# Transformer block: two half feed-forwards, self-attention with pooling, cross-attention, RMS norms

A Trainium2 kernel in Tile, and a series of changes to it. Each change is traced through the code, then its result is given.

The kernel runs one block on 256 tokens of width 1024. Each product with a streamed weight tile sums three float32r terms from high and low parts of weights and activations, in PSUM or, in `wide_chunk`, with the last addition on VectorE. Weights arrive as a packed stream of 128 x 128 tiles in units of eight; `get` loads and splits units ahead of their use and runs the deferred steps. ScalarE writes high parts, squares, table functions and copies out of PSUM, VectorE writes low parts and residual sums, and GpSimd does the pooling windows in SBUF. The PSUM pools `pacc` with six slots and `psm` with two hold the accumulators; the framework derives waits from the recorded reads and writes of each tile and hands a slot on after its last access.

## The inputs

The reference program's inputs, by name, type and shape:

~~~text
x: float32 [1, 256, 1024]
mem: float32 [1, 256, 1024]
ffn1_pre_g: float32 [1, 1024]
ffn1_w_gate: float32 [1, 1024, 2816]
ffn1_w_up: float32 [1, 1024, 2816]
ffn1_w_down: float32 [1, 2816, 1024]
ffn1_post_g: float32 [1, 1024]
mix_pre_g: float32 [1, 1024]
w_in: float32 [1, 1024, 2048]
pool_w: float32 [1, 4, 128, 128]
pool_scale: float32 [1, 512]
w_out: float32 [1, 1024, 1024]
mix_post_g: float32 [1, 1024]
xa_pre_g: float32 [1, 1024]
mem_g: float32 [1, 1024]
xa_wq: float32 [1, 1024, 1024]
xa_wkv: float32 [1, 1024, 2048]
xa_wo: float32 [1, 1024, 1024]
xa_post_g: float32 [1, 1024]
ffn2_pre_g: float32 [1, 1024]
ffn2_w_gate: float32 [1, 1024, 2816]
ffn2_w_up: float32 [1, 1024, 2816]
ffn2_w_down: float32 [1, 2816, 1024]
ffn2_post_g: float32 [1, 1024]
~~~

## The kernel

This version passes the check below. Parts that the changes do not touch are left out, as marked.

~~~python
import numpy as np
import concourse.bass as bass
import concourse.bacc as bacc
import concourse.tile as tile
from concourse import mybir
from concourse.bass_utils import run_bass_kernel_spmd
F32 = mybir.dt.float32
F32R = mybir.dt.float32r
AF = mybir.ActivationFunctionType
ALU = mybir.AluOpType
AX = mybir.AxisListType
PSUM = bass.MemoryType.PSUM
P = 128
D = 1024
S = 256
ND = D // P
NF = 2816 // P
HEADS = 8
XH = 4
WINDOWS = (2, 4, 8, 16)
EPS = 1e-6
NEG = -1e30
PAD = 16
UNIT = 8
LEAD = 4
LATE = 3
LAG = 4
GAINS = ("ffn1_pre_g", "mix_pre_g", "xa_pre_g", "mem_g", "ffn2_pre_g", "pool_scale")
POSTS = ("ffn1_post_g", "mix_post_g", "xa_post_g", "ffn2_post_g")
class Program:
    def __init__(self):
        self.steps, self.tiles = [], []
    def add(self, run, tiles=()):
        self.steps.append(run)
        self.tiles.extend(tiles)
class Weights:
    def __init__(self, nc, pools, dram, tiles):
        self.nc, self.pools, self.dram = nc, pools, dram
        self.tiles = tiles
# ... lines 40 to 44 left out
    def _load(self, u, n=2):
# ... lines 46 to 48 left out
        t = self.pools["raw"].tile([P, 2, UNIT * P], F32, name="wraw")
# ... lines 50 to 52 left out
    def _make(self, u, engine=None):
        self._load(u)
        raw = self.raw[u]
        hi = self.pools["hi"].tile([P, UNIT * P], F32R, name="whi")
        lo = self.pools["lo"].tile([P, UNIT * P], F32R, name="wlo")
# ... lines 58 to 63 left out
    def open_in_parts(self, n_units, load, split):
        h = UNIT * P // 2
        steps = []
        for u in range(n_units):
            if u % 2 == 0:
                pair = self.pools["raw"].tile([P, 2, UNIT * P], F32, name="wraw")
            raw = pair[:, u % 2, :]
            hi = self.pools["hi"].tile([P, UNIT * P], F32R, name="whi")
            lo = self.pools["lo"].tile([P, UNIT * P], F32R, name="wlo")
            for i in range(2):
                n = 2 if u == i == 0 else 1
                parts = [slice(i * h + j * h // n, i * h + (j + 1) * h // n) for j in range(n)]
                load(2 * u + i)
                for s in parts:
                    self.nc.sync.dma_start(raw[:, s], self.dram[u, :, s])
                steps.append((raw, hi, lo, parts))
            self.raw[u], self.split[u] = raw, (hi, lo)
        self.made = n_units
        self._load(n_units, 1)
        self._load(n_units + 1, 1)
        for c, (raw, hi, lo, parts) in enumerate(steps):
            hi_x, lo_x = split(c)
            hi_x()
            for s in parts:
                self.nc.scalar.copy(hi[:, s], raw[:, s])
            lo_x()
            for s in parts:
                self.nc.vector.tensor_tensor(lo[:, s], raw[:, s], hi[:, s].bitcast(F32), op=ALU.subtract)
    def ahead(self, n):
        while self.made <= min((self.pos - 1) // UNIT + n, self.n_units - 1):
            self._make(self.made)
            self.made += 1
    def defer(self, run):
        self.later.append(run)
    def flush(self):
        while self.later:
            self.later.pop(0)()
    def get(self, n=1):
        u, i = divmod(self.pos, UNIT)
        if i == 0:
            ahead, engine = self.pace.pop(0) if self.pace else (LEAD, None)
            while self.made <= min(u + ahead, self.n_units - 1):
                self._make(self.made, engine)
                self.made += 1
            now, self.later = self.later, []
            for run in now:
                run()
        self.pos += n
        assert i + n <= UNIT
        hi, lo = self.split[u]
        s = slice(i * P, (i + n) * P)
        return hi[:, s], lo[:, s]
def build(nc, io, tiles_only=False):
    pr = Program()
    st = {}
    def small(name="sm"):
        return st["psm"].tile([P, 512], F32, name=name, tag="sm")
    def accum():
        return st["pacc"].tile([P, 512], F32, name="acc")
    def tmp(shape, name, **kw):
        return st["tmp"].tile(shape, F32, name=name, **kw)
    def keep(shape, name):
        return st["keep"].tile(shape, F32, name=name)
    def xsplit():
        return st["xs"].tile([P, ND, 2 * S], F32R, name="xs")
    def gain(name, c):
        j = GAINS.index(name) * ND + c
        return st["gain"][:, j:j + 1]
    def half_gain(c):
        return st["half"][:, c:c + 1]
    def defer(run):
        st["w"].defer(run)
    def table(func):
        pr.add(lambda: st["tc"].keep_in_program_order(nc.scalar.preload_act_table(func)))
    def product(o, w, X, first, last):
        hi, lo = w
        nc.tensor.matmul(o, lo, X[:, :S], start=first, stop=False, skip_group_check=True)
        nc.tensor.matmul(o, hi, X[:, :S], start=False, stop=False, skip_group_check=True)
        nc.tensor.matmul(o, hi, X[:, S:], start=False, stop=last, skip_group_check=True)
    def halves(ps):
        return [ps[:, :S], ps[:, S:]]
    def split_hi(X, k, src, g):
        nc.scalar.activation(X[:, k, :S], src, AF.Copy, scale=g)
    def split_lo(X, k, src, g):
        nc.vector.scalar_tensor_tensor(X[:, k, S:], src, g, X[:, k, :S].bitcast(F32),
                                       op0=ALU.mult, op1=ALU.subtract)
    def split_plain(X, k, src, eng=nc and nc.vector):
        nc.scalar.copy(X[:, k, :S], src)
        eng.tensor_tensor(X[:, k, S:], src, X[:, k, :S].bitcast(F32), op=ALU.subtract)
    def chunk(name, X, nk, col, evac, alloc=accum):
        def run():
            ps = alloc()[:, :S]
            for k in range(nk):
                product(ps, st["w"].get(), st[X][:, k, :], k == 0, k == nk - 1)
            evac(ps)
        pr.add(run, [(name, k * P, col) for k in range(nk)])
    def wide(ps, ws, Xs, first, last):
        for i, (hi, lo) in enumerate(ws):
            nc.tensor.matmul(ps[:, S:], lo, Xs[i][:, :S], start=first and i == 0, stop=False, skip_group_check=True)
        for i, (hi, lo) in enumerate(ws):
            nc.tensor.matmul(ps, hi, Xs[i], start=False, stop=last and i == 1, skip_group_check=True)
    def wide_chunk(X, ps, o):
        for k in range(0, ND, 2):
            wide(ps, [st["w"].get() for _ in range(2)], [st[X][:, k + i, :] for i in range(2)], k == 0, k == ND - 2)
        c = tmp([P, S], "cmb")
        nc.scalar.copy(c, ps[:, S:])
        nc.vector.tensor_tensor(o, ps[:, :S], c, op=ALU.add)
    def wide_pair(name, X, cols, done, between=None):
        box = []
        def half(s):
            def run():
                if s == 0:
                    box.append(tmp([P, 2 * S], "wide", bufs=1))
                wide_chunk(X, accum(), box[0][:, s * S:(s + 1) * S])
                if s:
                    done(box[0])
            return run
        for s in range(2):
            pr.add(half(s), [(name, k * P, cols[s]) for k in range(ND)])
            if between and not s:
                between()
    def pair(name, X, cols, done, between=None, alloc=accum):
        names = [name] * 2 if isinstance(name, str) else name
        box = []
        def half(s):
            def run():
                if s == 0:
                    box.append(alloc())
                for k in range(ND):
                    product(halves(box[0])[s], st["w"].get(), st[X][:, k, :], s == k == 0, k == ND - 1)
                if s:
                    done(box[0])
            return run
        for s in range(2):
            pr.add(half(s), [(names[s], k * P, cols[s]) for k in range(ND)])
            if between and not s:
                between()
    def group(name, X, cols, done, before=None, hi_first=False):
        def run():
            ps = [accum() for _ in range(2)]
            o = [h for p in ps for h in halves(p)]
            def by_lo(ws, k, first):
                for i, (hi, lo) in enumerate(ws):
                    nc.tensor.matmul(o[i], lo, st[X][:, k, :S], start=first and i % 2 == 0,
                                     stop=k == ND - 1 and hi_first, skip_group_check=True)
            def by_hi(ws, k, first):
                for i, (hi, lo) in enumerate(ws):
                    nc.tensor.matmul(o[i], hi, st[X][:, k, :S], start=first and i % 2 == 0,
                                     stop=False, skip_group_check=True)
                    nc.tensor.matmul(o[i], hi, st[X][:, k, S:], start=False,
                                     stop=k == ND - 1 and not hi_first, skip_group_check=True)
            steps = (by_hi, by_lo) if hi_first else (by_lo, by_hi)
            for k in range(ND):
                if before:
                    before(k)
                ws = [st["w"].get() for _ in cols]
                for i, by in enumerate(steps):
                    by(ws, k, k == i == 0)
            done(ps)
        names = [name] * len(cols) if isinstance(name, str) else name
        pr.add(run, [(n, k * P, c) for k in range(ND) for n, c in zip(names, cols)])
    def rows(name, X, c0, done):
        box = []
        def step(q):
            def run():
                if q == 0:
                    box.extend([accum(), accum()])
                for k in (2 * q, 2 * q + 1):
                    hi, lo = st["w"].get(4)
                    for t in range(2):
                        a = st[X][:, k, t * P:(t + 1) * P]
                        b = st[X][:, k, S + t * P:S + (t + 1) * P]
                        nc.tensor.matmul(box[t], a, hi, start=k == 0, stop=False)
                        nc.tensor.matmul(box[t], a, lo, start=False, stop=False)
                        nc.tensor.matmul(box[t], b, hi, start=False, stop=k == ND - 1)
                if q == 3:
                    done(box)
            return run
        return [(step(q), [(name, k * P, c0 + c * P) for k in (2 * q, 2 * q + 1) for c in range(4)])
                for q in range(4)]
    def sums_root(sums, name):
        s = tmp([P, 2], "rs")
        nc.vector.tensor_reduce(s, sums, axis=AX.X, op=ALU.add)
        inverse_root(s, name)
    def inverse_root(sums, name):
        s = tmp([P, 2], "rt")
        nc.scalar.activation(s, sums, AF.Sqrt, bias=st["eps"], scale=1.0 / D)
        r = st["r" + name] = keep([P, 2], "rc" + name)
        nc.vector.reciprocal(r, s)
    def rms_spread(name):
        pb = small("pb")
        r = st["r" + name]
        for t in range(2):
            nc.tensor.matmul(pb[:, t * P:(t + 1) * P], r[:, t:t + 1].to_broadcast([P, P]), st["ident"],
                             start=True, stop=True)
        return pb
    def row_product(X, acc, k, first, last, t, d, w):
        a = X[:, k, t * P:(t + 1) * P]
        b = X[:, k, S + t * P:S + (t + 1) * P]
# ... lines 263 to 267 left out
    HALVES = [slice(0, 512), slice(512, 1024)]
    def row_acc():
        st["acc"] = [[accum() for _ in HALVES] for _ in range(2)]
    def row_step(X, k, first):
        w = st["w"].get(UNIT)
        for t in range(2):
            for d in HALVES:
                row_product(X, st["acc"], k, first, False, t, d, w)
    def row_sums(parts, ks, ws, t, factor, later=None, between={}):
        ys = st["ys"]
        s = tmp([P, 8], "fs")
        last = len(HALVES) - 1
        for i, d in enumerate(HALVES):
            for j, (k, w) in enumerate(zip(ks, ws)):
                row_product(parts(k), st["acc"], 0, False, j == len(ks) - 1, t, d, w)
                if (i, j) in between:
                    between[i, j]()
            a = st["acc"][t][i]
            q = tmp([P, 512], "q")
            nc.scalar.activation(q, a, AF.Square, accum_out=s[:, i:i + 1])
            def scaled(a=a, d=d):
                nc.vector.scalar_tensor_tensor(ys[:, t, d], a, factor, st["post"][:, d], op0=ALU.mult, op1=ALU.mult)
            if i == last and later is not None:
                later.append(scaled)
            else:
                scaled()
            if i == 0:
                nc.vector.tensor_scalar(s[:, 4:5], s[:, 0:1], 1.0 / D, EPS, op0=ALU.mult, op1=ALU.add)
        return s, last
    def row_root(sums, between=None):
        s, last = sums
        nc.scalar.activation(s[:, 5:6], s[:, last:last + 1], AF.Sqrt, bias=s[:, 4:5], scale=1.0 / D)
        if between:
            between()
        nc.vector.reciprocal(s[:, 6:7], s[:, 5:6])
        return s[:, 6:7]
    def quarter(i):
        return slice(i * S, (i + 1) * S)
    def row_add(t, d, r):
        x = st["xt"][:, t, d]
        nc.vector.scalar_tensor_tensor(x, st["ys"][:, t, d], r, x, op0=ALU.mult, op1=ALU.add)
    def x_turn(t, chunks, alloc):
        ps = alloc()
        for i, c in enumerate(chunks):
            nc.tensor.transpose(ps[:, i * P:(i + 1) * P], st["xt"][:, t, c * P:(c + 1) * P], st["ident"])
            st["turned", t, c] = ps[:, i * P:(i + 1) * P]
    def x_root():
        sums_root(st["xsum"], "x")
    def x_spread():
        pb = rms_spread("x")
        rB = st["rBx"] = keep([P, S], "rBx")
        nc.scalar.copy(rB, pb[:, :S])
    def post_load(i):
        st["post"] = keep([P, D], "post")
        sp(st["post"], io["post"][i:i + 1, :].to_broadcast([P, D]))
    def row_end(parts, ks, weights, factor, nxt, pre, fillers):
        box = {}
        def x_hi(t, c):
            nc.scalar.activation(st[nxt][:, c, t * P:(t + 1) * P], st["turned", t, c], AF.Copy, scale=gain(pre, c))
        def x_lo(t, c):
            X = st[nxt]
            nc.vector.scalar_tensor_tensor(X[:, c, S + t * P:S + (t + 1) * P], st["turned", t, c], gain(pre, c),
                                           X[:, c, t * P:(t + 1) * P].bitcast(F32), op0=ALU.mult, op1=ALU.subtract)
        def products():
            st["w"].pace = [(LEAD, None)] * (LATE - 1)
            if fillers:
                st["w"].pace += [(LEAD - 1, None)] * 5
            ws = [st["w"].get(UNIT) for _ in ks]
            st["w"].flush()
            st["ys"] = keep([P, 2, D], "y")
            r = row_root(row_sums(parts, ks, ws, 0, factor))
            st[nxt] = xsplit()
            st["xsum"] = tmp([P, 2, 2], "xsum")
            for d in HALVES:
                row_add(0, d, r)
            box["later"] = []
            between = {} if fillers else {(1, i): lambda i=i: turn_first(i) for i in range(2)}
            box["sums"] = row_sums(parts, ks, ws, 1, factor, box["later"], between)
            if fillers:
                for i in range(2):
                    x_turn(0, range(4 * i, 4 * i + 4), small)
        def turn_first(i):
            x_turn(0, range(4 * i, 4 * i + 4), small)
            if i == 0:
                for c in range(3):
                    x_hi(0, c)
        def middle():
            if fillers:
                r = row_root(box["sums"])
                for c in range(ND):
                    x_hi(0, c)
                for i in range(2):
                    row_add(1, quarter(i), r)
                box["later"][0]()
                for i in range(2, 4):
                    row_add(1, quarter(i), r)
                for c in range(ND):
                    x_lo(0, c)
                return
            for c in range(4):
                x_lo(0, c) if c < 3 else (x_hi(0, c), x_lo(0, c))
            box["r"] = row_root(box["sums"])
        def turned(i):
            def run():
                cs = range(4 * i, 4 * i + 4)
                x_turn(1, cs, accum)
                for c in cs:
                    x_hi(1, c)
                for c in cs:
                    x_lo(1, c)
            return run
        def before(j):
            if j == 1:
                k_flush()
            if j in (2, 4, 6, 7):
                rows_square(st["xt"], st["xsum"], {2: 0, 4: 1, 6: 2, 7: 3}[j])
        def early(k):
            r = box["r"]
            if k == 0:
                for c in range(4, ND):
# ... lines 388 to 404 left out
        def late(k):
# ... lines 406 to 413 left out
            if k == 2:
                x_root()
            if k in (1, 3, 5):
                st["w"].ahead(k // 2 + 1)
        pr.add(products, weights)
        pr.add(middle)
        for i, f in enumerate(fillers):
            pr.add(*f)
            pr.add(turned(i))
        return before if fillers else (early, late)
    def start():
        X = st["xs_ffn1"] = xsplit()
        st["xf"] = keep([P, ND, S], "y")
        nc.scalar.dma_start(st["gain"], io["gain"])
        nc.gpsimd.memset(st["eps"], EPS)
        nc.gpsimd.memset(st["one"], 1.0)
        nc.scalar.preload_act_table(AF.Sqrt)
        nc.scalar.dma_start(st["xf"][:, 1:3, :], io["x"][:, 1:3, :])
        warm = tmp([P, S], "cmb")
        nc.vector.memset(warm, 0.0)
        ps = small("warm")
        for _ in range(10):
            nc.tensor.matmul(ps[:, :P], warm[:, :P], warm[:, :P], start=True, stop=True)
        def load(c):
            s = {0: slice(0, 1), 2: slice(3, 5), 4: slice(5, 8)}.get(c)
            if s:
                nc.sync.dma_start(st["xf"][:, s, :], io["x"][:, s, :])
        def split(c):
            g = gain("ffn1_pre_g", c)
            return lambda: split_hi(X, c, st["xf"][:, c, :], g), lambda: split_lo(X, c, st["xf"][:, c, :], g)
        st["w"].open_in_parts(ND // 2, load, split)
        nc.scalar.dma_start(st["const"][:, :P], io["const"][:, :P])
        for g, w in enumerate(WINDOWS):
            nc.vector.tensor_scalar(st["half"][:, g:g + 1], gain("pool_scale", g), 1.0 / w, None, op0=ALU.mult)
    def sp(out, src):
        dma = nc.sync.dma_start(out, src)
        if not st["fixed"]:
            st["tc"].keep_in_program_order(dma)
    def rows_square(src, sums, i):
        t, half = divmod(i, 2)
        q = tmp([P, 512], "q")
        nc.scalar.activation(q, src[:, t, half * 512:(half + 1) * 512], AF.Square,
                             accum_out=sums[:, t, half:half + 1])
    def x_squares():
        for i in range(2):
            x = st["xf"][:, 4 * i:4 * i + 4, :]
            nc.scalar.activation(x, x, AF.Square)
        n = ND
        while n > 1:
            n //= 2
            x = st["xf"][:, :n, :]
            nc.vector.tensor_tensor(x, x, st["xf"][:, n:2 * n, :], op=ALU.add)
    def x_sums():
        ps = small("sums")
        for t in range(2):
            nc.tensor.matmul(ps[:, t:t + 1], st["xf"][:, 0, t * P:(t + 1) * P], st["one"], start=True, stop=True)
        inverse_root(ps[:, :2], "x")
    def xt_load():
        sp(st["xt"], io["xt"])
    def mem_rows():
        m = st["m"] = keep([P, 2, D], "y")
        sp(m, io["memt"])
    def mem_squares():
        st["tc"].keep_in_program_order(nc.scalar.preload_act_table(AF.Sqrt))
        st["msum"] = tmp([P, 2, 2], "msum", bufs=1)
        for i in range(4):
            rows_square(st["m"], st["msum"], i)
        sums_root(st["msum"], "mem")
        st["tc"].keep_in_program_order(nc.scalar.preload_act_table(AF.Silu))
    def mem_spread():
        pb = rms_spread("mem")
        rB = st["rBmem"] = keep([P, S], "rBmem")
        nc.scalar.copy(rB, pb[:, :S])
    def mem_load():
        m = st["m"] = keep([P, ND, S], "y")
        sp(m, io["mem"])
        sp(st["poolw"], io["poolw"])
        sp(st["const"][:, P:], io["const"][:, P:])
        post_load(0)
    def mem_chunk(c):
        if c == 0:
            st["xs_mem"] = xsplit()
        t = tmp([P, S], "cmb")
        nc.vector.scalar_tensor_tensor(t, st["m"][:, c, :], gain("mem_g", c), st["rBmem"],
                                       op0=ALU.mult, op1=ALU.mult)
        split_plain(st["xs_mem"], c, t)
    def ffn(n, X, before, aside, last):
        wg, wu, wd = (f"ffn{n}_w_{s}" for s in ("gate", "up", "down"))
        def gate_up(f, done):
            box = []
            def half(s):
                def run():
                    ps = (accum, small)[s]()
                    if s == 0:
                        box.append(st["ffn"].tile([P, 2, S], F32, name="gu", bufs=6))
                    wide_chunk(X, ps, box[0][:, s, :])
                    if s:
                        done(box[0])
                return run
            return [(half(s), [(w, k * P, f * P) for k in range(ND)]) for s, w in enumerate((wg, wu))]
        def finish(f, t):
            src = t
            if f < 2:
                t = st["ffn"].tile([P, 2, S], F32, name="gu", bufs=6)
                src = src.rearrange("p (i s) -> p i s", i=2)
            nc.vector.tensor_tensor(t, src, st["rBx"][:, None, :].to_broadcast([P, 2, S]), op=ALU.mult)
            def rest():
                nc.scalar.activation(t[:, 0, :], t[:, 0, :], AF.Silu)
                nc.vector.tensor_tensor(t[:, 0, :], t[:, 0, :], t[:, 1, :], op=ALU.mult)
                h = st["h", f] = st["ffn"].tile([P, 1, 2 * S], F32R, name="h", bufs=LAG + 4)
                split_plain(h, 0, t[:, 0, :])
            defer(rest)
        early = []
        first = 3 if n == 1 else 2
        def opened():
            x_spread()
            for f, t in enumerate(early):
                finish(f + (2 if n == 2 else 0), t)
        def row_group(early, late):
            def run():
                st["w"].pace = [(3 - i, None) for i in range(4)]
                ws = [st["w"].get(4) for _ in range(ND)]
                ps = [accum() for _ in range(2)]
                for t, ahead in enumerate((early, late)):
                    for k, (hi, lo) in enumerate(ws):
                        ahead(k)
                        a = st[X][:, k, t * P:(t + 1) * P]
                        b = st[X][:, k, S + t * P:S + (t + 1) * P]
                        nc.tensor.matmul(ps[t], a, hi, start=k == 0, stop=False)
                        nc.tensor.matmul(ps[t], a, lo, start=False, stop=False)
                        nc.tensor.matmul(ps[t], b, hi, start=False, stop=k == ND - 1)
                st["rows"] = ps
                st["w"].pace = [(n, None) for n in (2, 2, 3, 3, 3)]
            pr.add(run, [(n, k * P, c * P) for k in range(ND) for n in (wg, wu) for c in range(2)])
        def row_h():
            st["hrow"] = []
            for t, ps in enumerate(st["rows"]):
                r = st["rx"][:, t:t + 1]
                g = st["ffn"].tile([P, S], F32, name="hrow", bufs=2)
# ... lines 553 to 555 left out
        def turn_h():
# ... lines 557 to 561 left out
            for c in range(2):
                h = st["h", c] = st["ffn"].tile([P, 1, 2 * S], F32R, name="h", bufs=LAG + 4)
                split_plain(h, 0, ps[:, c * S:(c + 1) * S])
        def down(k):
            if k == 0:
                pr.add(row_acc)
            pr.add(lambda: row_step(st["h", k], 0, k == 0), [(wd, k * P, c * P) for c in range(ND)])
# ... lines 569 to 575 left out
        for f in range(2, NF):
            gate, up = gate_up(f, early.append if f < first + 1 else lambda t, f=f: finish(f, t))
            pr.add(*gate)
            if f == 2 and n == 1:
                side(x_squares)
            if f == first and n == 1:
                side(x_sums)
            if f == first + 1:
                side(opened)
            if f == 5 and n == 2:
                side(turn_h)
            pr.add(*up)
            for run in aside.get(f, ()):
                pr.add(run)
            for k in {2: [], 3: [], 4: [], 5: [0], 6: [1, 2], 7: [3]}.get(f, [f - LAG]):
                down(k)
        down(NF - LATE - 1)
        ks = list(range(NF - LATE, NF))
        side(lambda: st["w"].defer(roots_next))
        return last(lambda k: st["h", k], ks, [(wd, k * P, c * P) for k in ks for c in range(ND)])
    def roots_next():
        load = nc.scalar.preload_act_table(AF.Sqrt)
        if not st["fixed"]:
            st["tc"].keep_in_program_order(load)
    def last_rows(parts, ks, weights):
        def run():
            ws = [st["w"].get(UNIT) for _ in ks]
            st["w"].flush()
            ys = st["ys"] = keep([P, 2, D], "y")
            xt = st["xt"]
            for t in range(2):
                o = io["out"][t * P:(t + 1) * P, :]
                later = [] if t else None
                s = row_sums(parts, ks, ws, t, 0.5, later)
                if t == 0:
                    r = row_root(s)
                    for i in range(4):
                        row_out(t, quarter(i), r)
                    for a, b in ((0, 512), (512, 1024)):
                        nc.sync.dma_start(o[:, a:b], ys[:, t, a:b])
                    continue
                turn = accum()
                nc.tensor.matmul(turn[:, :P], st["ident"], xt[:, t, :P], start=True, stop=False,
                                 skip_group_check=True)
                r = row_root(s, later[0])
                diag = tmp([P, P], "diag", bufs=1)
                nc.scalar.activation(diag, st["ident"], AF.Copy, scale=r)
                nc.tensor.matmul(turn[:, :P], diag, ys[:, t, :P], start=False, stop=True,
                                 skip_group_check=True)
                for d in (slice(512, 1024), slice(P, 512)):
                    row_out(t, d, r)
                nc.scalar.copy(ys[:, t, :P], turn[:, :P])
                nc.sync.dma_start(o[:, 512:], ys[:, t, 512:])
                nc.scalar.dma_start(o[:, :P], ys[:, t, :P])
                nc.sync.dma_start(o[:, P:512], ys[:, t, P:512])
        pr.add(run, weights)
    def row_out(t, d, r):
        o = st["ys"][:, t, d]
        nc.vector.scalar_tensor_tensor(o, o, r, st["xt"][:, t, d], op0=ALU.mult, op1=ALU.add)
    def self_scores(c, alloc):
        ps = [alloc(), alloc()]
        for lo, n, m in ((P, S, 0), (0, P, S)):
            for h in range(2):
                o = 64 * h
                q, k = st["qk"][o:o + 64, c, lo:lo + P], st["qk"][o:o + 64, 4 + c, :n]
                nc.tensor.matmul(ps[h][:, m:m + n], q, k, start=True, stop=True)
        for h in range(2):
            self_softmax(2 * c + h, ps[h])
    def self_softmax(h, ps):
        slope = 2.0 ** (-8.0 * (h + 1) / HEADS)
        s = st["ps"][:, h, :]
        nc.vector.scalar_tensor_tensor(s, ps[:, :3 * P], 0.125 / slope, st["bias"], op0=ALU.mult, op1=ALU.add)
        m = st["mid"].tile([P, 8], F32, name="mx", bufs=8)
        nc.vector.tensor_reduce(m[:, 0:1], s[:, :S], axis=AX.X, op=ALU.max)
# ... lines 650 to 653 left out
        def finish():
            nc.vector.reciprocal(m[:, 6:8], m[:, 4:6])
            nc.vector.tensor_scalar(s[:, :S], s[:, :S], m[:, 6:7], None, op0=ALU.mult)
            nc.vector.tensor_scalar(s[:, S:], s[:, S:], m[:, 7:8], None, op0=ALU.mult)
        defer(finish)
    def self_turn(h, alloc=small):
        s = st["ps"][:, h, :]
        pt = alloc()
        nc.tensor.transpose(pt[:, :P], s[:, S:], st["ident"])
        nc.tensor.transpose(pt[:, P:S], s[:, :P], st["ident"])
        nc.tensor.transpose(pt[:, S:S + P], s[:, P:S], st["ident"])
        nc.scalar.copy(s, pt[:, :3 * P])
# ... lines 666 to 674 left out
    def pool_in(g):
        def evac(ps):
            a = st["pin", g] = st["self"].tile([P, S + PAD], F32, name=f"pin{g}")
            nc.gpsimd.memset(a[:, :PAD], 0.0)
            st["pps", g] = ps
        return evac
    def pool_windows(g):
        W = S + PAD
        a = st["pin", g]
        aw = st["self"].tile([P, S], F32, name="aw", bufs=2)
        nc.vector.tensor_tensor(a[:, PAD:], st["pps", g], st["rBx"], op=ALU.mult)
        nc.scalar.mul(aw, a[:, PAD:], float(WINDOWS[g]))
        cur, w = a, 1
        while w < WINDOWS[g]:
            b = st["self"].tile([P, W], F32, name="win", bufs=2)
            last = 2 * w == WINDOWS[g]
            if not last:
                nc.gpsimd.tensor_copy(b[:, :w], cur[:, :w])
            lo = PAD if last else w
            nc.gpsimd.tensor_tensor(b[:, lo:], cur[:, lo:], cur[:, lo - w:W - w], op=ALU.add)
            cur, w = b, 2 * w
        nc.gpsimd.tensor_tensor(cur[:, PAD:2 * PAD], cur[:, PAD:2 * PAD], st["rcnt"][:, g, :], op=ALU.mult)
        nc.gpsimd.tensor_tensor(a[:, PAD:], cur[:, PAD:], aw, op=ALU.subtract)
        st["dlt", g] = a[:, PAD:]
    def pool_out(g):
        po = accum()
        nc.tensor.matmul(po[:, :S], st["poolw"][:, g, :], st["dlt", g], start=True, stop=True)
        X, sc = st["xs_mixo"], st["half"][:, g:g + 1]
        nc.scalar.activation(X[:, 4 + g, :S], po[:, :S], AF.Copy, scale=sc)
        nc.vector.scalar_tensor_tensor(X[:, 4 + g, S:], po[:, :S], sc, X[:, 4 + g, :S].bitcast(F32),
                                       op0=ALU.mult, op1=ALU.subtract)
    def xa_scores(h):
# ... lines 707 to 715 left out
        if h == 0:
            st["xps"] = st["mid"].tile([P, XH, 2, S], F32, name="ps")
        s = st["xps"][:, h]
        m = st["mid"].tile([P, 8], F32, name="mx", bufs=8)
# ... lines 720 to 724 left out
        def finish():
            nc.vector.reciprocal(m[:, 6:8], m[:, 4:6])
            for t in range(2):
                nc.vector.tensor_scalar(s[:, t, :], s[:, t, :], m[:, 6 + t:7 + t], None, op0=ALU.mult)
        defer(finish)
    def xa_turn(h):
# ... lines 731 to 736 left out
        X = st["xs_pt"][:, 2 * h:2 * h + 2, :]
# ... lines 738 to 740 left out
    def xa_values(h):
        X = st["xs_xao"]
# ... lines 743 to 756 left out
    def seam(on):
        pr.add(("seam", on))
    def side(func, *args):
        pr.add(lambda: func(*args))
    def collect(emit, *args, **kw):
        held = pr.steps, pr.tiles
        pr.steps, pr.tiles = [], []
        emit(*args, **kw)
        (run,), t = pr.steps, pr.tiles
        pr.steps, pr.tiles = held
        return run, t
    def v_done(ps):
        for t in range(2):
            nc.scalar.activation(st["v"][:, t, :], ps[t], AF.Copy, scale=st["rx"][:, t:t + 1])
    def xv_done(off):
        def done(ps):
            for t in range(2):
                hi, lo = st["xvh"][:, t, off:off + 512], st["xvl"][:, t, off:off + 512]
                nc.scalar.copy(hi, ps[t])
                nc.vector.tensor_tensor(lo, ps[t], hi.bitcast(F32), op=ALU.subtract)
        return done
    def split_pair(X, c, ps):
        ps = ps.rearrange("p (i s) -> p i s", i=2)
        hi, lo = X[:, c:c + 2, :S], X[:, c:c + 2, S:]
        nc.scalar.copy(hi, ps)
        nc.vector.tensor_tensor(lo, ps, hi.bitcast(F32), op=ALU.subtract)
    def scaled_pair(dst, c, ps):
        nc.vector.tensor_tensor(st[dst][:, c:c + 2, :], ps.rearrange("p (i s) -> p i s", i=2),
                                st["rBx"][:, None, :].to_broadcast([P, 2, S]), op=ALU.mult)
    seam(True)
    pr.add(start)
    pr.add(("open", "ffn"))
    aside = {12: [xt_load], 4: [mem_rows], 8: [mem_squares], 9: [mem_spread, mem_load]}
    for c in range(ND):
        aside.setdefault(11 + c, []).append(lambda c=c: mem_chunk(c))
    def enter():
        st["xk"] = st["mid"].tile([P, ND, 2 * S], F32R, name="xk")
    def enter_self():
        st["qk"] = st["self"].tile([P, ND, S], F32, name="qk")
        st["v"] = st["self"].tile([P, 2, 512], F32, name="v")
    waiting = []
    def k_out(c):
        return lambda ps: waiting.append(lambda: split_pair(st["xk"], c, ps))
    def k_flush():
        while waiting:
            waiting.pop(0)()
    def collect(emit, *args, **kw):
        held = pr.steps, pr.tiles
        out = []
        add = pr.add
        pr.add = lambda run, tiles=(): out.append((run, tiles))
        emit(*args, **kw)
        pr.add = add
        return out
    K = [collect(wide_pair if c in (2, 6) else pair, "xa_wkv", "xs_mem", [c * P, (c + 1) * P], k_out(c))
         for c in range(0, ND, 2)]
    V = [s for half in range(2)
         for s in rows("xa_wkv", "xs_mem", D + 512 * half, xv_done(512 * half))]
    vv = rows("w_in", "xs_mix", D, v_done)
    def fill(q):
        pr.add(*q.pop(0))
    def fill_pair():
        for run in K.pop(0):
            pr.add(*run)
    def from_ffn1(parts, ks, weights):
        def to_mid():
            pass
        seam(True)
        return row_end(parts, ks, weights, 0.5, "xs_mix", "mix_pre_g", K.pop(0))
    run = ffn(1, "xs_ffn1", None, aside, from_ffn1)
    pr.add(("close", "ffn"))
    pr.add(("open", "mid"))
    pr.add(enter)
    pr.add(("open", "self"))
    pr.add(enter_self)
    side(post_load, 1)
    held = {}
    group("w_in", "xs_mix", [c * P for c in range(4)], lambda ps: held.update(q=ps), before=run)
    seam(False)
    wide_pair("w_in", "xs_mix", [4 * P, 5 * P], lambda ps: held.update(k=ps), lambda: side(x_root))
    table(AF.Exp)
    side(x_spread)
    def q_out():
        for i, ps in enumerate(held["q"]):
            scaled_pair("qk", 2 * i, ps)
        scaled_pair("qk", 4, held["k"])
    def enter_mix():
        st["xs_mixo"] = xsplit()
        st["ps"] = st["mid"].tile([P, HEADS, 3 * P], F32, name="ps")
    side(enter_mix)
    def pool_pair(g):
        def done(ps):
            for i in (g, g - 1):
                pool_in(i)(halves(ps)[g - i])
                pool_windows(i)
        wide_pair("w_in", "xs_mix", [(12 + g) * P, (11 + g) * P], done)
    side(q_out)
    wide_pair("w_in", "xs_mix", [6 * P, 7 * P], lambda ps: scaled_pair("qk", 6, ps))
    side(self_scores, 0, small)
    side(self_scores, 1, accum)
    pool_pair(3)
    side(self_scores, 2, small)
    side(self_scores, 3, accum)
    pool_pair(1)
    fill(vv)
    side(self_turn, 0, accum)
    side(self_turn, 1, accum)
    fill(vv)
    side(self_turn, 2, accum)
    side(self_turn, 3, accum)
    fill(vv)
    side(pool_out, 3)
    side(pool_out, 2)
    fill(vv)
    side(self_turn, 4)
    side(self_turn, 5)
    k = K.pop(0)
    pr.add(*k[0])
    side(pool_out, 1)
    side(pool_out, 0)
    pr.add(*k[1])
    table(AF.Sqrt)
    side(self_turn, 6)
    side(self_turn, 7)
    pr.add(row_acc)
    order = [7, 6, 5, 4, 0, 1, 2, 3]
    def w_out(k):
        return [("w_out", k * P, c * P) for c in range(ND)]
    for j, k in enumerate(order[:ND - LATE]):
        pr.add(lambda k=k, j=j: row_step(st["xs_mixo"], k, j == 0), w_out(k))
        if j == 0:
            side(k_flush)
            for c in range(4):
                side(self_values, c, accum if c % 2 else small)
    seam(True)
    ks = order[ND - LATE:]
# ... lines 893 to 896 left out
    def enter_xa():
        for n in ("xvh", "xvl"):
            st[n] = st["xa"].tile([P, 2, D], F32R, name=n)
# ... lines 900 to 903 left out
    def xq_out():
        st["xs_q"] = xsplit()
        for i, ps in enumerate(held["q"]):
            split_pair(st["xs_q"], 2 * i, ps)
    def xq_root():
        x_root()
        rq = st["rq"] = keep([P, 2], "rq")
        nc.vector.tensor_scalar(rq, st["rx"], 1.0 / 16, None, op0=ALU.mult)
    side(xq_out)
    side(xq_root)
    table(AF.Exp)
    for c in (4, 6):
        wide_pair("xa_wq", "xs_xa", [c * P, (c + 1) * P], lambda ps, c=c: split_pair(st["xs_q"], c, ps))
    k = K.pop(0)
    pr.add(*k[0])
    pr.add(*k[1])
    side(k_flush)
    def enter_pt():
        st["xs_pt"] = xsplit()
# ... lines 923 to 944 left out
    def wo(k):
        return [("xa_wo", k * P, c * P) for c in range(ND)]
# ... lines 947 to 958 left out
    with tile.TileContext(nc) as tc:
        with (tc.tile_pool(name="keep", bufs=1) as kp,
              tc.tile_pool(name="raw", bufs=4) as raw,
              tc.tile_pool(name="hi", bufs=LEAD + 3) as hi,
              tc.tile_pool(name="lo", bufs=LEAD + 3) as lo,
              tc.tile_pool(name="xs", bufs=3) as xs,
              tc.tile_pool(name="tmp", bufs=2) as tp,
              tc.tile_pool(name="psm", bufs=2, space=PSUM) as psm,
              tc.tile_pool(name="pacc", bufs=6, space=PSUM) as pacc,
# ... lines 968 to 983 left out
            for step in pr.steps:
# ... lines 985 to 999 left out
                area[name] = tc.tile_pool(name=name, bufs=1)
# ... lines 1001 to 1003 left out
def constants():
    i = np.arange(P)[:, None]
    k = np.arange(S)[None, :]
    ident = np.eye(P, dtype=np.float32)
    far = np.where(k <= i + P, k - (i + P), NEG)
    near = np.where(k[:, :P] <= i, k[:, :P] - i, NEG)
    t = np.arange(PAD)
    cnt = np.stack([w / np.minimum(t + 1, w) for w in WINDOWS]).reshape(1, -1)
    return np.concatenate([ident, far, near, np.broadcast_to(cnt, (P, 4 * PAD))], axis=1).astype(np.float32)
def kernel(**inputs):
    a = {n: np.asarray(v) for n, v in inputs.items()}
    def features_first(m):
        return np.ascontiguousarray(m[0].T.reshape(ND, P, S).transpose(1, 0, 2))
    def tokens_first(m):
        return np.ascontiguousarray(m[0].reshape(2, P, D).transpose(1, 0, 2))
    tiles = build(None, None, tiles_only=True)
    units = len(tiles) // UNIT
    assert units * UNIT == len(tiles)
    w = np.empty((units, P, UNIT * P), np.float32)
    for j, (name, r, c) in enumerate(tiles):
        u, i = divmod(j, UNIT)
        w[u, :, i * P:(i + 1) * P] = a[name][0, r:r + P, c:c + P]
    gains = np.zeros((P, len(GAINS) * ND), np.float32)
    for j, n in enumerate(GAINS):
        v = a[n][0].reshape(-1, P).T
        gains[:, j * ND:j * ND + v.shape[1]] = v
    arrays = dict(
        x=features_first(a["x"]),
        mem=features_first(a["mem"]),
        memt=tokens_first(a["mem"]),
        gain=gains,
        poolw=np.ascontiguousarray(a["pool_w"][0].transpose(1, 0, 2)),
        const=constants(),
        xt=tokens_first(a["x"]),
        post=np.concatenate([a[n] for n in POSTS], axis=0),
        w=w,
    )
    nc = bacc.Bacc("TRN2", target_bir_lowering=False, num_devices=1, dynamic_dma_scratch_size=1024)
    io = {n: nc.dram_tensor(n, v.shape, mybir.dt.from_np(v.dtype), kind="ExternalInput").ap()
          for n, v in arrays.items()}
    io["out"] = nc.dram_tensor("out_0_dram", (S, D), F32, kind="ExternalOutput").ap()
    build(nc, io)
    res = run_bass_kernel_spmd(nc, [arrays], core_ids=[0])
    return res.results[0]["out_0_dram"].reshape(1, S, D)
~~~

## The check

Each version is built for the chip and then run in the instruction-level simulator with its race detector on. The run must end, and the outputs must be finite and agree with the reference within bounds. A version can fail by a data race (a PSUM bank conflict among them), a semaphore race, a deadlock, NaN or inf, wrong values, a read of memory that it has not written, or a refusal by the build. The simulator fills memory that was never written with NaN and refuses most reads of bytes that still belong to an earlier tile. Tile gives a tile its slot at its first write; tiles of one tag take their slots in the order in which the code first writes them, while other ready work may be reordered; a deadlock over slots is found when the kernel is built.

## Change 1, to the kernel above

~~~diff
--- before.py
+++ after.py
@@ -833,7 +833,7 @@
     held = {}
     group("w_in", "xs_mix", [c * P for c in range(4)], lambda ps: held.update(q=ps), before=run)
     seam(False)
-    wide_pair("w_in", "xs_mix", [4 * P, 5 * P], lambda ps: held.update(k=ps), lambda: side(x_root))
+    pair("w_in", "xs_mix", [4 * P, 5 * P], lambda ps: held.update(k=ps), lambda: side(x_root))
     table(AF.Exp)
     side(x_spread)
     def q_out():
~~~

The key projection for column tiles 4 and 5 of `w_in` moves from `wide_pair`, which combines its sums into an SBUF tile, to `pair`, which hands `held["k"]` a PSUM accumulator. Two things are to be checked: whether `pacc` has slots for every accumulator live until `q_out` reads `held["k"]`, and whether the second half's first matmul, issued with `start=False`, overwrites its columns of the shared bank.

`pacc` has `bufs=6`. Three of the four accumulators of `row_acc` are last read in `products` and the fourth in `middle` by `box["later"][0]()`, the two of `turned` by its own `x_hi` and `x_lo`, and the filler's by `k_flush` at `j == 1`. All of these are traced before the key projection. From its first write to `q_out`, `x_root` and `enter_mix` touch no PSUM, and `x_spread` takes `pb` from `psm`. Two slots from `group` and one from `pair` are held, three of six, and no read stands behind a later accumulator.

In `pair` the argument `first` is `s == k == 0`, so only half 0's first matmul carries `start=True`. The Trainium skill's page "PSUM — Partial Sum Buffer" states that it clears the written bits of the whole 2 KiB bank on the quadrants written, here all four. Half 0 then sets bits only in columns `:S`. Half 1's first matmul finds clear bits and overwrites, and its other 23 add. `scaled_pair` reads the result on VectorE beside `rBx` in SBUF.

Verdict: it passes the check.

Result: the version passed the check.

## Change 2, to the kernel above

~~~diff
--- before.py
+++ after.py
@@ -371,9 +371,11 @@
             def run():
                 cs = range(4 * i, 4 * i + 4)
                 x_turn(1, cs, accum)
+                if i == 0:
+                    for c in range(4, 8):
+                        x_lo(0, c)
                 for c in cs:
                     x_hi(1, c)
-                for c in cs:
                     x_lo(1, c)
             return run
         def before(j):
~~~

In `turned`, the first call now also issues `x_lo(0, c)` for chunks 4 to 7, and `x_hi(1, c)` and `x_lo(1, c)` alternate per chunk. Two things are to be checked: whether `st["turned", 0, c]` for those chunks still owns its `psm` slot at that read, and whether every write of the `xs_mix` low parts leaves the right value before `group` reads it.

`products` turns token half 0 with `x_turn(0, range(4 * i, 4 * i + 4), small)`, two `sm` tiles that fill both `psm` slots. The filler halves take `accum`, `turned` calls `x_turn(1, cs, accum)`, `group` takes `accum`, and `before` runs only `k_flush` and `rows_square`. The next `small` in the code is `pb` in `x_spread`, after `group`. `turned` sets only the keys `"turned", 1, c`, so `st["turned", 0, c]` still names the tile holding chunks 4 to 7, and that tile owns its slot.

`middle` has already run `x_hi(0, c)` and `x_lo(0, c)` for all eight chunks. The repeated `x_lo(0, c)` reads the turned chunk, the gain and the high columns `0:P`, none changed since, and writes `S:S + P`, which it does not read. The same value is stored again.

For token half 1, `x_hi(1, c)` writes `P:2P` of a chunk before `x_lo(1, c)` reads it, in either loop shape. Both low halves of every chunk are written before `group` reads `st[X][:, k, S:]`.

Verdict: it passes the check.

Result: the version passed the check.

## Change 3, to the kernel above

This one passes the check and is taken as given; some later changes start from it.

~~~diff
--- before.py
+++ after.py
@@ -432,7 +432,7 @@
         warm = tmp([P, S], "cmb")
         nc.vector.memset(warm, 0.0)
         ps = small("warm")
-        for _ in range(10):
+        for _ in range(8):
             nc.tensor.matmul(ps[:, :P], warm[:, :P], warm[:, :P], start=True, stop=True)
         def load(c):
             s = {0: slice(0, 1), 2: slice(3, 5), 4: slice(5, 8)}.get(c)
~~~

## Change 4, on top of change 3

~~~diff
--- before.py
+++ after.py
@@ -75,7 +75,8 @@
                 parts = [slice(i * h + j * h // n, i * h + (j + 1) * h // n) for j in range(n)]
                 load(2 * u + i)
                 for s in parts:
-                    self.nc.sync.dma_start(raw[:, s], self.dram[u, :, s])
+                    queue = self.nc.scalar if u == s.start == 0 else self.nc.sync
+                    queue.dma_start(raw[:, s], self.dram[u, :, s])
                 steps.append((raw, hi, lo, parts))
             self.raw[u], self.split[u] = raw, (hi, lo)
         self.made = n_units
@@ -424,21 +425,28 @@
     def start():
         X = st["xs_ffn1"] = xsplit()
         st["xf"] = keep([P, ND, S], "y")
-        nc.scalar.dma_start(st["gain"], io["gain"])
+        first = st["x0"] = st["ffn"].tile([P, 2 * S], F32, name="gu", bufs=6)
+        n = S + len(GAINS) * ND
+        nc.sync.dma_start(first[:, :n], io["first"])
         nc.gpsimd.memset(st["eps"], EPS)
         nc.gpsimd.memset(st["one"], 1.0)
-        nc.scalar.preload_act_table(AF.Sqrt)
-        nc.scalar.dma_start(st["xf"][:, 1:3, :], io["x"][:, 1:3, :])
         warm = tmp([P, S], "cmb")
         nc.vector.memset(warm, 0.0)
         ps = small("warm")
-        for _ in range(8):
+        for _ in range(7):
             nc.tensor.matmul(ps[:, :P], warm[:, :P], warm[:, :P], start=True, stop=True)
         def load(c):
-            s = {0: slice(0, 1), 2: slice(3, 5), 4: slice(5, 8)}.get(c)
+            if c == 1:
+                nc.scalar.preload_act_table(AF.Sqrt)
+                nc.scalar.dma_start(st["xf"][:, 1:3, :], io["x"][:, 1:3, :])
+            s = {2: slice(3, 5), 4: slice(5, 8)}.get(c)
             if s:
                 nc.sync.dma_start(st["xf"][:, s, :], io["x"][:, s, :])
         def split(c):
+            if c == 0:
+                x, g = first[:, :S], first[:, S:S + 1]
+                return (lambda: nc.vector.tensor_scalar(X[:, 0, :S], x, g, None, op0=ALU.mult),
+                        lambda: (split_lo(X, 0, x, g), nc.vector.tensor_copy(st["gain"], first[:, S:n])))
             g = gain("ffn1_pre_g", c)
             return lambda: split_hi(X, c, st["xf"][:, c, :], g), lambda: split_lo(X, c, st["xf"][:, c, :], g)
         st["w"].open_in_parts(ND // 2, load, split)
@@ -455,9 +463,8 @@
         nc.scalar.activation(q, src[:, t, half * 512:(half + 1) * 512], AF.Square,
                              accum_out=sums[:, t, half:half + 1])
     def x_squares():
-        for i in range(2):
-            x = st["xf"][:, 4 * i:4 * i + 4, :]
-            nc.scalar.activation(x, x, AF.Square)
+        for o, x in ((st["xf"][:, 0, :], st["x0"][:, :S]), 2 * (st["xf"][:, 1:4, :],), 2 * (st["xf"][:, 4:8, :],)):
+            st["tc"].keep_in_program_order(nc.scalar.activation(o, x, AF.Square))
         n = ND
         while n > 1:
             n //= 2
@@ -587,7 +594,8 @@
             pr.add(*up)
             for run in aside.get(f, ()):
                 pr.add(run)
-            for k in {2: [], 3: [], 4: [], 5: [0], 6: [1, 2], 7: [3]}.get(f, [f - LAG]):
+            held = {2: [], 3: [], 4: [], 5: [0], 6: [1, 2], 7: [3]} if n == 1 else {2: [], 3: [], 4: [], 5: [], 6: [0, 1], 7: [2, 3]}
+            for k in held.get(f, [f - LAG]):
                 down(k)
         down(NF - LATE - 1)
         ks = list(range(NF - LATE, NF))
@@ -784,8 +792,8 @@
         nc.vector.tensor_tensor(st[dst][:, c:c + 2, :], ps.rearrange("p (i s) -> p i s", i=2),
                                 st["rBx"][:, None, :].to_broadcast([P, 2, S]), op=ALU.mult)
     seam(True)
+    pr.add(("open", "ffn"))
     pr.add(start)
-    pr.add(("open", "ffn"))
     aside = {12: [xt_load], 4: [mem_rows], 8: [mem_squares], 9: [mem_spread, mem_load]}
     for c in range(ND):
         aside.setdefault(11 + c, []).append(lambda c=c: mem_chunk(c))
@@ -872,9 +880,9 @@
     side(self_turn, 5)
     k = K.pop(0)
     pr.add(*k[0])
+    pr.add(*k[1])
     side(pool_out, 1)
     side(pool_out, 0)
-    pr.add(*k[1])
     table(AF.Sqrt)
     side(self_turn, 6)
     side(self_turn, 7)
@@ -1031,7 +1039,7 @@
         x=features_first(a["x"]),
         mem=features_first(a["mem"]),
         memt=tokens_first(a["mem"]),
-        gain=gains,
+        first=np.concatenate([features_first(a["x"])[:, 0], gains], axis=1),
         poolw=np.ascontiguousarray(a["pool_w"][0].transpose(1, 0, 2)),
         const=constants(),
         xt=tokens_first(a["x"]),
~~~

The first x chunk and the gains now arrive together in a `gu` tile, `start` runs after the `ffn` pool opens, one weight load changes queue, and some `down` and `pool_out` steps move. Two things are to be checked: whether the six `gu` slots suffice while `st["x0"]` lives until `x_squares`, and whether `st["gain"]` and `st["xf"][:, 0, :]` are written before every read.

`pr.add(("open", "ffn"))` now precedes `pr.add(start)`, and `first` is the earliest of the `gu` tiles, `bufs=6`. Its last reader is the first `Square` of `x_squares`, placed after the gate half of `f == 2`. The printed first writes of `gu` through `opened` are `first`, the boxes of `f` 2, 3 and 4, and two in `finish` for `f < 2`: six. `x_squares` needs none of the later ones, so `first` is free before a seventh asks.

`io["first"]` has 256 + 48 = 304 columns, equal to `n`. Step 0 takes `x` and `g` from `first`, and its `lo_x` copies `first[:, S:n]` into `st["gain"]`. `open_in_parts` calls that before step 1's `hi_x`, the earliest reader of `gain`. `load` brings chunks 1 to 7 of `xf`; the first `Square` writes chunk 0 ahead of the adds.

In the second `ffn`, `down` still takes each `k` once. At `down(0)` tiles 0 to 6 of `h` are live, seven of `LAG + 4` = 8. Both moved `pool_out` calls precede the row steps reading chunks 5 and 4.

Verdict: it passes the check.

Result: the version passed the check.

## Change 5, on top of change 3

~~~diff
--- before.py
+++ after.py
@@ -294,11 +294,9 @@
             if i == 0:
                 nc.vector.tensor_scalar(s[:, 4:5], s[:, 0:1], 1.0 / D, EPS, op0=ALU.mult, op1=ALU.add)
         return s, last
-    def row_root(sums, between=None):
+    def row_root(sums):
         s, last = sums
         nc.scalar.activation(s[:, 5:6], s[:, last:last + 1], AF.Sqrt, bias=s[:, 4:5], scale=1.0 / D)
-        if between:
-            between()
         nc.vector.reciprocal(s[:, 6:7], s[:, 5:6])
         return s[:, 6:7]
     def quarter(i):
@@ -329,9 +327,7 @@
             nc.vector.scalar_tensor_tensor(X[:, c, S + t * P:S + (t + 1) * P], st["turned", t, c], gain(pre, c),
                                            X[:, c, t * P:(t + 1) * P].bitcast(F32), op0=ALU.mult, op1=ALU.subtract)
         def products():
-            st["w"].pace = [(LEAD, None)] * (LATE - 1)
-            if fillers:
-                st["w"].pace += [(LEAD - 1, None)] * 5
+            st["w"].pace = [(LEAD, None)] * (LATE - 1) + [(LEAD - 1 if fillers else LEAD, None)]
             ws = [st["w"].get(UNIT) for _ in ks]
             st["w"].flush()
             st["ys"] = keep([P, 2, D], "y")
@@ -361,7 +357,7 @@
                 box["later"][0]()
                 for i in range(2, 4):
                     row_add(1, quarter(i), r)
-                for c in range(ND):
+                for c in range(4):
                     x_lo(0, c)
                 return
             for c in range(4):
@@ -504,9 +500,16 @@
             def half(s):
                 def run():
                     ps = (accum, small)[s]()
+                    for k in range(ND):
+                        hi, lo = st["w"].get()
+                        x = st[X][:, k, :]
+                        nc.tensor.matmul(ps[:, S:], lo, x[:, :S], start=k == 0, stop=False, skip_group_check=True)
+                        nc.tensor.matmul(ps, hi, x, start=False, stop=k == ND - 1, skip_group_check=True)
                     if s == 0:
                         box.append(st["ffn"].tile([P, 2, S], F32, name="gu", bufs=6))
-                    wide_chunk(X, ps, box[0][:, s, :])
+                    c = tmp([P, S], "cmb")
+                    nc.scalar.copy(c, ps[:, S:])
+                    nc.vector.tensor_tensor(box[0][:, s, :], ps[:, :S], c, op=ALU.add)
                     if s:
                         done(box[0])
                 return run
@@ -602,36 +605,19 @@
             ws = [st["w"].get(UNIT) for _ in ks]
             st["w"].flush()
             ys = st["ys"] = keep([P, 2, D], "y")
-            xt = st["xt"]
             for t in range(2):
-                o = io["out"][t * P:(t + 1) * P, :]
-                later = [] if t else None
-                s = row_sums(parts, ks, ws, t, 0.5, later)
-                if t == 0:
-                    r = row_root(s)
-                    for i in range(4):
-                        row_out(t, quarter(i), r)
-                    for a, b in ((0, 512), (512, 1024)):
-                        nc.sync.dma_start(o[:, a:b], ys[:, t, a:b])
-                    continue
-                turn = accum()
-                nc.tensor.matmul(turn[:, :P], st["ident"], xt[:, t, :P], start=True, stop=False,
-                                 skip_group_check=True)
-                r = row_root(s, later[0])
-                diag = tmp([P, P], "diag", bufs=1)
-                nc.scalar.activation(diag, st["ident"], AF.Copy, scale=r)
-                nc.tensor.matmul(turn[:, :P], diag, ys[:, t, :P], start=False, stop=True,
-                                 skip_group_check=True)
-                for d in (slice(512, 1024), slice(P, 512)):
-                    row_out(t, d, r)
-                nc.scalar.copy(ys[:, t, :P], turn[:, :P])
-                nc.sync.dma_start(o[:, 512:], ys[:, t, 512:])
-                nc.scalar.dma_start(o[:, :P], ys[:, t, :P])
-                nc.sync.dma_start(o[:, P:512], ys[:, t, P:512])
+                r = row_root(row_sums(parts, ks, ws, t, 0.5))
+                for i in range(4):
+                    d = quarter(i)
+                    o, x = ys[:, t, d], st["xt"][:, t, d]
+                    if i == 3:
+                        nc.scalar.activation(o, o, AF.Copy, scale=r)
+                        nc.gpsimd.tensor_tensor(o, o, x, op=ALU.add)
+                    else:
+                        nc.vector.scalar_tensor_tensor(o, o, r, x, op0=ALU.mult, op1=ALU.add)
+                for a, b in ((0, 256), (256, 512), (512, 1024)):
+                    nc.sync.dma_start(io["out"][t * P:(t + 1) * P, a:b], ys[:, t, a:b])
         pr.add(run, weights)
-    def row_out(t, d, r):
-        o = st["ys"][:, t, d]
-        nc.vector.scalar_tensor_tensor(o, o, r, st["xt"][:, t, d], op0=ALU.mult, op1=ALU.add)
     def self_scores(c, alloc):
         ps = [alloc(), alloc()]
         for lo, n, m in ((P, S, 0), (0, P, S)):
@@ -808,8 +794,7 @@
         emit(*args, **kw)
         pr.add = add
         return out
-    K = [collect(wide_pair if c in (2, 6) else pair, "xa_wkv", "xs_mem", [c * P, (c + 1) * P], k_out(c))
-         for c in range(0, ND, 2)]
+    K = [collect(pair, "xa_wkv", "xs_mem", [c * P, (c + 1) * P], k_out(c)) for c in range(0, ND, 2)]
     V = [s for half in range(2)
          for s in rows("xa_wkv", "xs_mem", D + 512 * half, xv_done(512 * half))]
     vv = rows("w_in", "xs_mix", D, v_done)
@@ -833,7 +818,7 @@
     held = {}
     group("w_in", "xs_mix", [c * P for c in range(4)], lambda ps: held.update(q=ps), before=run)
     seam(False)
-    wide_pair("w_in", "xs_mix", [4 * P, 5 * P], lambda ps: held.update(k=ps), lambda: side(x_root))
+    pair("w_in", "xs_mix", [4 * P, 5 * P], lambda ps: held.update(k=ps), lambda: side(x_root))
     table(AF.Exp)
     side(x_spread)
     def q_out():
@@ -849,9 +834,9 @@
             for i in (g, g - 1):
                 pool_in(i)(halves(ps)[g - i])
                 pool_windows(i)
-        wide_pair("w_in", "xs_mix", [(12 + g) * P, (11 + g) * P], done)
+        pair("w_in", "xs_mix", [(12 + g) * P, (11 + g) * P], done)
     side(q_out)
-    wide_pair("w_in", "xs_mix", [6 * P, 7 * P], lambda ps: scaled_pair("qk", 6, ps))
+    pair("w_in", "xs_mix", [6 * P, 7 * P], lambda ps: scaled_pair("qk", 6, ps))
     side(self_scores, 0, small)
     side(self_scores, 1, accum)
     pool_pair(3)
@@ -913,7 +898,7 @@
     side(xq_root)
     table(AF.Exp)
     for c in (4, 6):
-        wide_pair("xa_wq", "xs_xa", [c * P, (c + 1) * P], lambda ps, c=c: split_pair(st["xs_q"], c, ps))
+        pair("xa_wq", "xs_xa", [c * P, (c + 1) * P], lambda ps, c=c: split_pair(st["xs_q"], c, ps))
     k = K.pop(0)
     pr.add(*k[0])
     pr.add(*k[1])
~~~

Several projections move from `wide_pair` to `pair`, `gate_up` gets its own matmul loop, `last_rows` is simplified, and `row_end` changes its pacing and its `x_lo` range. Two things are to be checked: whether the `pacc` slots cover the accumulators that `pair` keeps until `q_out` and `k_flush`, and whether every chunk of `xs_mix` has both low token halves written before `group` reads them.

With every entry of `K` built by `pair`, one accumulator lives from `k[0]` until `k_flush`. In the mixer it stands beside one `po` at a time, then beside the four of `row_acc`; `k_flush` follows the first `row_step` and precedes `self_values`. That is five of six `pacc` slots. `group` and the key `pair` hold three until `q_out`. This place holds.

`st[nxt] = xsplit()` in `products` is a new tile. `x_lo(0, c)` writes low columns `S:S + P` of chunk `c`, and `x_lo(1, c)` writes `S + P:2S`. `from_ffn1` passes `K.pop(0)` as `fillers`, so `middle` takes its first branch: `x_hi(0, c)` for eight chunks, `x_lo(0, c)` for `range(4)`, then `return`. `turned` writes token half 1 only, and `before` runs only `k_flush` and `rows_square`. Columns 256 to 383 of chunks 4 to 7 have no writer.

In `group`, `k` 0 to 3 read complete chunks. At `k == 4`, `by_lo` reads `:S`, which is complete; then `by_hi` reads `st[X][:, k, S:]`, with 128 of its 256 columns never written in this `xs` tile.

Verdict: it reads memory that it has not written, or goes out of bounds.

Result: the version read memory that it had not written, or went out of bounds.

~~~text
RuntimeError: Attempt to read data for sbuf tensor xs_1902 (id: 303) accessed memory that's partially uninitialized
~~~

## Change 6, on top of change 4

~~~diff
--- before.py
+++ after.py
@@ -841,7 +841,7 @@
     held = {}
     group("w_in", "xs_mix", [c * P for c in range(4)], lambda ps: held.update(q=ps), before=run)
     seam(False)
-    wide_pair("w_in", "xs_mix", [4 * P, 5 * P], lambda ps: held.update(k=ps), lambda: side(x_root))
+    pair("w_in", "xs_mix", [4 * P, 5 * P], lambda ps: held.update(k=ps), lambda: side(x_root))
     table(AF.Exp)
     side(x_spread)
     def q_out():
@@ -857,9 +857,9 @@
             for i in (g, g - 1):
                 pool_in(i)(halves(ps)[g - i])
                 pool_windows(i)
-        wide_pair("w_in", "xs_mix", [(12 + g) * P, (11 + g) * P], done)
+        pair("w_in", "xs_mix", [(12 + g) * P, (11 + g) * P], done)
     side(q_out)
-    wide_pair("w_in", "xs_mix", [6 * P, 7 * P], lambda ps: scaled_pair("qk", 6, ps))
+    pair("w_in", "xs_mix", [6 * P, 7 * P], lambda ps: scaled_pair("qk", 6, ps))
     side(self_scores, 0, small)
     side(self_scores, 1, accum)
     pool_pair(3)
~~~

Three `wide_pair` call sites on `w_in`, serving the keys and the pool inputs, become `pair`, so their consumers receive PSUM accumulators instead of SBUF tiles. Two things are to be checked: whether only engines that can reach PSUM read `held["k"]` and `st["pps", g]`, and whether `pacc` has a slot for each accumulator live between `group`, `q_out`, `self_scores` and `pool_windows`.

`held["k"]` and the accumulator of column tiles 6 and 7 are read only by `scaled_pair`, a VectorE `tensor_tensor` whose other operand `rBx` is in SBUF. `st["pps", g]` is read only by `nc.vector.tensor_tensor(a[:, PAD:], st["pps", g], st["rBx"], op=ALU.mult)`. The GpSimd steps of `pool_windows` work on `a`, `b`, `aw` and `rcnt`, and its memset in `pool_in` writes `a`, all outside PSUM. The Trainium skill's page "PSUM — Partial Sum Buffer" bars GpSimd from PSUM; no such access arises.

`k_flush` at `j == 1` reads the filler's accumulator inside `group`. At `q_out` the live ones are two from `group` and the keys: three of six. The next `pair` is read by its own `done`. `self_scores` holds two at a time, read by `self_softmax` in the same step, and each `pool_pair` holds one until its `done` has run both `pool_windows`.

Within each `pair`, only `s == k == 0` has `start=True`; it clears the bank's written bits, so half 1 overwrites first and then adds.

Verdict: it passes the check.

Result: the version passed the check.

## Change 7, on top of change 4

~~~diff
--- before.py
+++ after.py
@@ -75,8 +75,7 @@
                 parts = [slice(i * h + j * h // n, i * h + (j + 1) * h // n) for j in range(n)]
                 load(2 * u + i)
                 for s in parts:
-                    queue = self.nc.scalar if u == s.start == 0 else self.nc.sync
-                    queue.dma_start(raw[:, s], self.dram[u, :, s])
+                    self.nc.sync.dma_start(raw[:, s], self.dram[u, :, s])
                 steps.append((raw, hi, lo, parts))
             self.raw[u], self.split[u] = raw, (hi, lo)
         self.made = n_units
~~~

In `open_in_parts`, the first part of the first weight unit is loaded from the sync queue, like all other parts, instead of the scalar queue. Two things are to be checked: whether the copy into `hi` waits for that load of `raw` whichever queue issues it, and whether the sync queue's order with the `first` load and the `load` callbacks leaves no wait unsatisfiable.

`nc.scalar.copy(hi[:, s], raw[:, s])` reads exactly the slice that `self.nc.sync.dma_start(raw[:, s], self.dram[u, :, s])` writes earlier in the code. The wait comes from this recorded write, whichever engine issues the transfer. Sharing the scalar engine gave the copy nothing: the Trainium skill's page "DMA: Bandwidth & Descriptors" states that data has landed only once the completion semaphore has its full 16, and that SP and ACT transfers run on the same 16 engines. The copy waits for that completion in either case, and so does the VectorE subtraction reading `raw[:, s]`.

Up to the end of the loading loop in `open_in_parts`, the sync queue issues `first`, then nine weight parts (three for unit 0, two each for units 1 to 3), with the `load` transfers of `c` 2 and 4 among them: twelve. Their destinations are the first `gu` tile of six, two `raw` pairs of four slots, and `xf`, the first tile named `y`. None reuses a slot, so none waits on compute. ScalarE may wait on these transfers, but none of them waits on a ScalarE step that reads them, so no circle closes here.

Verdict: it passes the check.

Result: the version passed the check.
